# A change to a kernel

A Trainium2 kernel in Tile for eight cores. Each change is traced through the code before it is run; then its result is given, and at the end why.

## The inputs

From the reference program:

~~~python
D_MODEL = 1024
BATCH = 1
SEQ = 256
DEPTH = 2
N_MIXERS = 2
DIFF_HEAD_DIM = 64
DIFF_HEADS = D_MODEL // (2 * DIFF_HEAD_DIM)
MOBA_HEAD_DIM = 64
MOBA_HEADS = D_MODEL // MOBA_HEAD_DIM
MOBA_BLOCK = 256
MOBA_TOPK = 3
Q_BLOCK = 128
MOBA_Q_CHUNK = 16
D_FF = 2816
N_EXPERTS = 8
TOP_K_EXPERTS = 2
D_EXPERT = 3584
NORM_EPS = 1e-6
SUBLN_EPS = 1e-5
N_DIFF_LAYERS = (DEPTH + 1) // 2
N_MOBA_LAYERS = DEPTH // 2
kernel_name = 'hybrid_diffattn_moba_moe_trunk'
_drawn_inputs = setup_float32
def setup_float32(seed: int = 0) -> dict:
    key = jax.random.key(0)
    ks = jax.random.split(key, 18)
    D = D_MODEL
    nrm = jax.random.normal
    return {
        'x': nrm(ks[0], (BATCH, SEQ, D), jnp.float32),
        'norm_mix': 1.0 + 0.02 * nrm(ks[1], (DEPTH, D), jnp.float32),
        'norm_ffn': 1.0 + 0.02 * nrm(ks[2], (DEPTH, D), jnp.float32),
        'diff_w_qkv': nrm(ks[3], (N_DIFF_LAYERS, D, 3 * D), jnp.float32) * D ** -0.5,
        'diff_w_o': nrm(ks[4], (N_DIFF_LAYERS, D, D), jnp.float32) * D ** -0.5,
        'diff_lambda': 0.1 * nrm(ks[5], (N_DIFF_LAYERS, 4, DIFF_HEAD_DIM), jnp.float32),
        'diff_subln': 1.0 + 0.02 * nrm(ks[6], (N_DIFF_LAYERS, 2 * DIFF_HEAD_DIM), jnp.float32),
        'moba_w_qkv': nrm(ks[7], (N_MOBA_LAYERS, D, 3 * D), jnp.float32) * D ** -0.5,
        'moba_w_o': nrm(ks[8], (N_MOBA_LAYERS, D, D), jnp.float32) * D ** -0.5,
        'ffn_w_gate': nrm(ks[9], (N_DIFF_LAYERS, D, D_FF), jnp.float32) * D ** -0.5,
        'ffn_w_up': nrm(ks[10], (N_DIFF_LAYERS, D, D_FF), jnp.float32) * D ** -0.5,
        'ffn_w_down': nrm(ks[11], (N_DIFF_LAYERS, D_FF, D), jnp.float32) * D_FF ** -0.5,
        'moe_router': nrm(ks[12], (N_MOBA_LAYERS, D, N_EXPERTS), jnp.float32) * D ** -0.5,
        'moe_w_gate': nrm(ks[13], (N_MOBA_LAYERS, N_EXPERTS, D, D_EXPERT), jnp.float32) * D ** -0.5,
        'moe_w_up': nrm(ks[14], (N_MOBA_LAYERS, N_EXPERTS, D, D_EXPERT), jnp.float32) * D ** -0.5,
        'moe_w_down': nrm(ks[15], (N_MOBA_LAYERS, N_EXPERTS, D_EXPERT, D), jnp.float32) * D_EXPERT ** -0.5,
        'final_norm': 1.0 + 0.02 * nrm(ks[16], (D,), jnp.float32),
    }
def setup_float32(seed=0):
    import zlib
    import numpy as np
    out = dict(_drawn_inputs(seed))
    spreads = {}
    factors = {}
    for name, (base, spread) in spreads.items():
        noise = np.random.default_rng([zlib.crc32(name.encode()), seed]).standard_normal(out[name].shape)
        drawn = base * np.exp(spread * noise) if base else spread * noise
        out[name] = __import__('jax').numpy.asarray(drawn.astype(out[name].dtype))
    for name, factor in factors.items():
        out[name] = (out[name] * factor).astype(out[name].dtype)
    return out
def setup_inputs():
    return {k: jnp.asarray(v).astype(jnp.bfloat16) for k, v in setup_float32(0).items()}
~~~

## The kernel

This version passes the check below. Parts that the changes do not touch are left out, as marked.

~~~python
import math
import numpy as np
import concourse.bass as bass
from concourse import mybir
BF = mybir.dt.bfloat16
F16 = mybir.dt.float16
F32 = mybir.dt.float32
I32 = mybir.dt.int32
U32 = mybir.dt.uint32
OP = mybir.AluOpType
AF = mybir.ActivationFunctionType
AX = mybir.AxisListType
GROUPS = [list(range(8))]
ALL = ("core_a", "core_b", "hbm")
NEG = -1.0e30
LAM_INIT = 0.8 - 0.6 * math.exp(0.0)
def input_shard_spec():
    return {
        "diff_w_o": (None, None, ALL),
        "moba_w_o": (None, None, ALL),
        "ffn_w_gate": (None, None, ALL),
        "ffn_w_up": (None, None, ALL),
        "ffn_w_down": (None, ALL, None),
        "moe_w_gate": (None, None, None, "hbm"),
        "moe_w_up": (None, None, None, "hbm"),
        "moe_w_down": (None, None, "hbm", None),
    }
def _alibi_table():
    t = np.zeros((8, 2, 3, 256), np.float16)
    pos = np.arange(256, dtype=np.float64)
    s8 = 2.0 ** (-8.0 * np.arange(1, 9) / 8)
    s16 = 2.0 ** (-8.0 * np.arange(1, 17) / 16)
    for c in range(8):
        for j, s in enumerate((s8[c], s16[2 * c], s16[2 * c + 1])):
            v = s * pos
            hi = v.astype(np.float16)
            t[c, 0, j] = hi
            t[c, 1, j] = (v - hi.astype(np.float64)).astype(np.float16)
    return t.reshape(8, 2, 768)
def kernel(tc, ins, outs):
    nc = tc.nc
    V, S, T, G = nc.vector, nc.scalar, nc.tensor, nc.gpsimd
# ... lines 43 to 46 left out
    def after(dma, inst):
        tc.add_manual_dep(
            dma.ins,
            inst.ins.name,
            mybir.DependencyInfo(mybir.DependencyClass.Sync, mybir.DependencyReason.DATA),
            reason="load order",
        )
    def load(out, in_, gate=None):
        d = nc.sync.dma_start(out=out, in_=in_)
        if gate is not None:
            after(d, gate)
        return d
    with tc.sbuf_pool(name="main", bufs=1) as P:
        wg = P.tile([128, 2, 8, 1792], BF, name="wg")
        wu = P.tile([128, 2, 8, 1792], BF, name="wu")
        wd0 = P.tile([128, 14, 1024], BF, name="wd0")
        with tc.sbuf_pool(name="ov", bufs=1) as OV, tc.sbuf_pool(name="hp", bufs=1) as H, tc.sbuf_pool(name="ep", bufs=1) as E, tc.sbuf_pool(name="small", bufs=1) as Q:
            x = OV.tile([128, 2, 1024], BF, name="x", offset=0)
            u0 = OV.tile([128, 8, 256], F16, name="u0", offset=4096)
            wq0 = OV.tile([128, 8, 384], BF, name="wq0", offset=8192)
            wfg = OV.tile([128, 8, 352], F16, name="wfg", offset=14336)
            wfu = OV.tile([128, 8, 352], F16, name="wfu", offset=14336 + 5632)
            wo0 = OV.tile([128, 8, 128], BF, name="wo0", offset=25600)
            wfd = H.tile([128, 3, 1024], BF, name="wfd", offset=0)
            wq1 = H.tile([128, 8, 384], F16, name="wq1", offset=6144)
            wo1 = H.tile([128, 8, 128], BF, name="wo1", offset=12288)
            _body(nc, tc, ins, outs, V, S, T, G, pid, alibi, pidt, after, load, P, OV, H, E, Q, locals())
def _body(nc, tc, ins, outs, V, S, T, G, pid, alibi, pidt, after, load, P, OV, H, E, Q, L):
# ... lines 75 to 77 left out
    def C(shape, dt, name):
        return P.tile(shape, dt, name=name)
    for t in range(2):
        load(x[:, t, :], ins["x"][0][t * 128 : (t + 1) * 128, :])
    grow = E.tile([32, 128], BF, name="grow", offset=8192)
# ... lines 83 to 85 left out
    def qkv_load(dst, w, gate=None):
        for j in range(3):
            load(
                dst[:, :, j * 128 : (j + 1) * 128],
                w[:, bass.ds(pid * 128 + j * 1024, 128)].rearrange("(k p) f -> p k f", p=128),
                gate,
            )
# ... lines 93 to 98 left out
    lamr = E.tile([128, 256], BF, name="lamr", offset=2048)
# ... lines 100 to 102 left out
    xr = OV.tile([128, 2, 128], BF, name="xr", offset=28160)
# ... lines 104 to 112 left out
    for n in range(2):
        load(gfb[:, 64 * n : 64 * n + 64], ins["final_norm"][bass.ds(pid * 64 + 512 * n, 64)].partition_broadcast(128))
    e0 = nc.sync.snap(pid // 2)
    ex = (bass.ds(e0, 1), bass.ds(nc.sync.snap(7 - e0), 1))
    WG = [ins["moe_w_gate"][0, e].rearrange("a (k p) f -> p (a k) f", p=128) for e in ex]
    WU = [ins["moe_w_up"][0, e].rearrange("a (k p) f -> p (a k) f", p=128) for e in ex]
    WD = [ins["moe_w_down"][0, e].rearrange("a (k p) f -> p (a k) f", p=128) for e in ex]
    queue = []
    def enqueue(o, i):
        queue.append((o, i))
    def more(n, gate):
        for _ in range(min(n, len(queue))):
            o, i = queue.pop(0)
            load(o, i, gate)
    for j in range(3):
        src = ins["moba_w_qkv"][0][:, bass.ds(pid * 128 + j * 1024, 128)].rearrange("(k p) f -> p k f", p=128)
        for h in range(2):
            k = slice(4 * h, 4 * h + 4)
            enqueue(wq1[:, k, j * 128 : (j + 1) * 128].bitcast(BF), src[:, k, :])
    src = ins["moba_w_o"][0].rearrange("(k p) f -> p k f", p=128)
    for h in range(2):
        enqueue(wo1[:, 4 * h : 4 * h + 4, :], src[:, 4 * h : 4 * h + 4, :])
    for e in range(2):
        for c in range(7):
            c = slice(c * 256, (c + 1) * 256)
            for sb, dr in ((wg, WG), (wu, WU)):
                for k in (slice(0, 4), slice(4, 8)):
                    enqueue(sb[:, e, k, c], dr[e][:, k, c])
        if e == 0:
            for q in range(4):
                c = slice(q * 256, (q + 1) * 256)
                for i, j in ((0, 4), (4, 8), (8, 11), (11, 14)):
                    enqueue(wd0[:, i:j, c], WD[0][:, i:j, c])
    onesf = C([128, 128], F32, "onesf")
    V.memset(onesf[:], 1.0)
    zb = C([128, 512], BF, "zb")
    V.memset(zb[:], 0.0)
    onesb = C([128, 128], BF, "onesb")
    V.memset(onesb[:], 1.0)
    m05 = C([128, 2], F32, "m05")
    V.memset(m05[:], -0.5)
    idf = C([128, 128], F32, "idf")
    G.affine_select(idf[:], onesf[:], pattern=[[1, 128]], compare_op=OP.is_equal, fill=0.0, base=0, channel_multiplier=-1)
    idb = C([128, 128], BF, "idb")
    S.copy(idb[:], idf[:])
    id16 = C([128, 128], F16, "id16")
    S.copy(id16[:], idf[:])
    mneg = C([128, 128], BF, "mneg")
    G.memset(mneg[:], 0.0)
# ... lines 162 to 168 left out
    vz = E.tile([128, 2, 2, 128], F16, name="vz", offset=11264)
    iot = OV.tile([128, 256], F16, name="iot", offset=27648)
# ... lines 171 to 174 left out
    def late_constants():
        V.memset(vz[:], 0.0)
        V.memset(meanb[:], 1.0 / 1024.0)
        G.iota(iot[:], pattern=[[1, 256]], base=-1024, channel_multiplier=0, allow_small_or_imprecise_dtypes=True)
        G.affine_select(ut[:], onesb[:], pattern=[[1, 128]], compare_op=OP.is_gt, fill=0.0, base=0, channel_multiplier=-1)
        V.tensor_scalar(out=m1024[:], in0=idf[:], scalar1=-1024.0, scalar2=None, op0=OP.mult)
    def rcols(ms, eps, name):
        r = Q.tile([128, 2], F32, name=name)
        if eps is not None:
            t = Q.tile([128, 2], F32, name=name + "t")
            V.tensor_scalar(out=t[:], in0=ms, scalar1=eps, scalar2=None, op0=OP.add)
            ms = t[:]
        G.tensor_tensor(out=r[:], in0=ms, in1=m05[:], op=OP.pow)
        return r
    def exchange(src, dst, **kw):
        with tc.collective(replica_groups=GROUPS, shared_outs=[dst], sems=1) as cc:
            (r,) = cc.sems
            inc = cc.remote_dma_broadcast_einops(dst, src, remote_sem=r, **kw)
            sent = G.memset(gate[:], 0.0)
            cc.wait_inc(r, inc, acquire=[dst])
        return sent
    def gather(src, dst):
        return exchange(src, dst, repeat="R p f -> S p R f")
    def ebuf(name, off, pool=OV):
        return pool.tile([128, 8, 256], F16, name=name, offset=off)
    with tc.psum_pool(name="ps", bufs=7) as PS, tc.manual_schedule(engines={mybir.EngineType.PE, mybir.EngineType.Pool}):
        def bank(shape=(128, 512), dt=F32):
            return PS.tile(list(shape), dt, name="bank", tag="bank", bufs=7)
        wps = PS.tile([128, 512], F32, name="wps", tag="wps", bufs=1)
        def warm(n):
            for _ in range(n):
                T.matmul(wps[:, 0:256], lhsT=zb[:, 0:128], rhs=zb[:, 0:256], start=True, stop=True)
        def rrow(rc):
            dg = E.tile([128, 2, 128], F32, name="dg", offset=10240)
            pr = bank()
            for t in range(2):
                V.tensor_scalar(out=dg[:, t, :], in0=idf[:], scalar1=rc[:, t : t + 1], scalar2=None, op0=OP.mult)
            for t in range(2):
                T.matmul(pr[:, t * 128 : (t + 1) * 128], lhsT=onesf[:], rhs=dg[:, t, :], start=True, stop=True)
            rb = Q.tile([128, 256], F32, name="rb", tag="rb")
            S.copy(rb[:], pr[:, 0:256])
            return rb[:]
        def squares(hall, off):
            sq = OV.tile([128, 8, 256], BF, name="sq", offset=off)
            V.tensor_tensor(out=sq[:, 0:3, :], in0=hall[:, 0:3, :], in1=hall[:, 0:3, :], op=OP.mult)
            S.activation(sq[:, 5:8, :], hall[:, 5:8, :], AF.Square)
            V.tensor_tensor(out=sq[:, 3:5, :], in0=hall[:, 3:5, :], in1=hall[:, 3:5, :], op=OP.mult)
            return sq
        def means(sq):
            pr = bank()
            for t in range(2):
                for k in range(8):
                    T.matmul(
                        pr[:, t : t + 1], lhsT=sq[:, k, t * 128 : (t + 1) * 128], rhs=meanb[:, 0:1],
                        start=(k == 0), stop=(k == 7),
                    )
            ms = Q.tile([128, 2], F32, name="ms", tag="ms", bufs=2)
            V.tensor_scalar(out=ms[:], in0=pr[:, 0:2], scalar1=1e-6, scalar2=None, op0=OP.add)
            return ms
        warm(9)
        pg = bank([128, 32], BF)
        T.transpose(pg[:, 0:32], grow[:], idb[0:32, 0:32])
        gT = C([128, 32], F32, "gT")
        V.tensor_copy(gT[:], pg[:, 0:32])
        ss0 = Q.tile([128, 2], F32, name="ss0")
        pt = [bank([128, 2, 256], BF) for _ in range(4)]
        for t in range(2):
            junk = E.tile([128, 1024], BF, name="junk", offset=4096 + 2048 * t)
            S.activation(junk[:], x[:, t, :], AF.Square, scale=1.0 / 32.0, accum_out=ss0[:, t : t + 1])
            for k in range(8):
                T.transpose(pt[k // 2][:, k % 2, t * 128 : (t + 1) * 128], x[:, t, k * 128 : (k + 1) * 128], idb[:])
        for k in range(8):
            if k in (3, 5, 7):
                S.activation(u0[:, k, :], pt[k // 2][:, k % 2, :], AF.Copy, scale=gT[:, k : k + 1])
            else:
                V.tensor_scalar(out=u0[:, k, :], in0=pt[k // 2][:, k % 2, :], scalar1=gT[:, k : k + 1], scalar2=None, op0=OP.mult)
        rc0 = rcols(ss0[:], 1e-6, "rc0")
        lp = E.tile([128, 2, 64], F32, name="lp", offset=0)
        l4 = lamr[:].rearrange("p (a b c) -> p a b c", a=2, b=2)
        V.tensor_tensor(out=lp[:], in0=l4[:, :, 0, :], in1=l4[:, :, 1, :], op=OP.mult)
        ls = Q.tile([128, 2], F32, name="ls")
        V.tensor_reduce(out=ls[:], in_=lp[:], axis=AX.X, op=OP.add)
        le = Q.tile([128, 2], F32, name="le")
        S.activation(le[:], ls[:], AF.Exp)
        nlam = C([128, 1], F32, "nlam")
        V.tensor_tensor(out=nlam[:], in0=le[:, 1:2], in1=le[:, 0:1], op=OP.subtract)
        V.tensor_scalar(out=nlam[:], in0=nlam[:], scalar1=-LAM_INIT, scalar2=None, op0=OP.add)
        subs = C([128, 1], F32, "subs")
        V.tensor_scalar(out=subs[:], in0=subl[:], scalar1=1.0 - LAM_INIT, scalar2=None, op0=OP.mult)
        def fold(dst, src, gcol, gate):
            for k in range(8):
                i = V.tensor_scalar(out=dst[:, k, :], in0=src[:, k, :], scalar1=gT[:, gcol + k : gcol + k + 1], scalar2=None, op0=OP.mult)
                after(i, gate)
        def project(hall, w, j, out):
            for k in range(8):
                T.matmul(out, lhsT=w[:, k, j * 128 : (j + 1) * 128], rhs=hall[:, k, :], start=(k == 0), stop=(k == 7))
        def attention(hall, w, norm, pair, kbi, ooff, pace):
# ... lines 272 to 280 left out
            kT = E.tile([128, 256], F16, name="kT", offset=4096)
# ... lines 282 to 286 left out
            v = E.tile([128, 2, 128], F16, name="v", offset=4608)
# ... lines 288 to 293 left out
            aT = E.tile([128, 2, 2, 256], F16, name="aT", offset=0)
# ... lines 295 to 303 left out
            for qt in range(2):
                nk = 128 * (qt + 1)
                nm = Q.tile([128, 2], F32, name="nm", tag="nm", bufs=2)
                i = V.tensor_reduce(out=nm[:], in_=sc[qt][:, :, 0:nk], axis=AX.X, op=OP.max, negate=True)
                more(pace[1 + qt], i)
                p.append(E.tile([128, 2, 256], F16, name="p", offset=2048 + 1024 * qt))
                dr.append(E.tile([128, 2, 128], F16, name="dr", offset=5120 + 512 * qt))
                for i in range(2):
                    sm = Q.tile([128, 1], F32, name="sm", tag="sm", bufs=4)
                    S.activation(p[qt][:, i, 0:nk], sc[qt][:, i, 0:nk], AF.Exp, bias=nm[:, i : i + 1], accum_out=sm[:])
                    rs = Q.tile([128, 1], F32, name="rs", tag="rs", bufs=4)
# ... lines 315 to 342 left out
            oT = Q.tile([128, 256], F16, name="oT", tag="snd", bufs=2)
            if pair:
                last = V.tensor_copy(oT[:], po_[0][:, 0:256])
            else:
                so = Q.tile([128, 2], F32, name="so")
                on = E.tile([128, 2, 128], F16, name="on", offset=4096)
                do = E.tile([128, 2, 128], F16, name="do", offset=5120)
                for t in range(2):
                    c = slice(t * 128, (t + 1) * 128)
                    jk = Q.tile([128, 128], BF, name="jk", tag="jk", bufs=2)
# ... lines 353 to 367 left out
        oall, ev, sent = attention(u0, wq0, lambda: (rc0, rrow(rc0)), False, 0, 0, (0, 0, 2, 1))
# ... lines 369 to 378 left out
        h1s = Q.tile([128, 256], F16, name="h1s", tag="snd", bufs=2)
        V.tensor_copy(h1s[:], ph[:, 0:256])
        h1T = E.tile([128, 256], F32, name="h1T", offset=6144)
        S.copy(h1T[:], ph[:, 0:256])
        hall = ebuf("h1all", 4096)
        sent = gather(h1s[:], hall[:])
        more(5, sent)
        warm(12)
        sq = squares(hall, 8192)
        aF = OV.tile([128, 3, 256], F16, name="aF", offset=12288)
# ... lines 389 to 402 left out
        for f in range(3):
            m = 128 if f < 2 else 96
            z = E.tile([128, 256], F32, name="z", offset=1024 * (f % 2))
            th = E.tile([128, 256], F32, name="th", offset=2048 + 1024 * (f % 2))
            V.tensor_tensor(out=z[0:m, :], in0=gu[f][0:m, 0, :], in1=rb1[0:m, :], op=OP.mult)
            S.activation(th[0:m, :], z[0:m, :], AF.Tanh, scale=0.5)
            V.scalar_tensor_tensor(out=th[0:m, :], in0=th[0:m, :], scalar=1.0, in1=z[0:m, :], op0=OP.add, op1=OP.mult)
            V.scalar_tensor_tensor(out=aF[0:m, f, :], in0=th[0:m, :], scalar=0.5, in1=gu[f][0:m, 1, :], op0=OP.mult, op1=OP.mult)
        warm(6)
        fs = ebuf("fs", 0)
        for b in range(4):
            pd = bank([128, 2, 256])
            for j in range(2):
                n = 2 * b + j
                for f in range(3):
                    m = 128 if f < 2 else 96
                    T.matmul(pd[:, j, :], lhsT=wfd[0:m, f, n * 128 : (n + 1) * 128], rhs=aF[0:m, f, :], start=(f == 0), stop=(f == 2))
            if b % 2 == 0:
                S.copy(fs[:, 2 * b : 2 * b + 2, :], pd[:])
            else:
                ev = V.tensor_copy(fs[:, 2 * b : 2 * b + 2, :], pd[:])
        fr = ebuf("fr", 8192)
        sent = exchange(fs[:], fr[:], rearrange="R p S f -> S p R f")
        more(3, sent)
        fold(wq1, wq1[:].bitcast(BF), 8, ev)
        fold(wr, wr[:].bitcast(BF), 24, ev)
        warm(12)
        ph = bank()
        for r in range(8):
            T.matmul(ph[:, 0:256], lhsT=id16[:], rhs=fr[:, r, :], start=(r == 0), stop=(r == 7))
        ft = E.tile([128, 256], F32, name="ft", offset=7168)
        V.tensor_tensor(out=ft[:], in0=ph[:, 0:256], in1=rb1, op=OP.mult)
        h2s = Q.tile([128, 256], F16, name="h2s", tag="snd", bufs=2)
        ev = V.tensor_tensor(out=h2s[:], in0=ft[:], in1=h1T[:], op=OP.add)
        hall = ebuf("h2all", 4096)
        sent = gather(h2s[:], hall[:])
        more(10, sent)
        h2T = E.tile([128, 256], F32, name="h2T", offset=8192)
        G.tensor_tensor(out=h2T[:], in0=ft[:], in1=h1T[:], op=OP.add)
        warm(12)
        sq = squares(hall, 8192)
        def norm1():
            ms = means(sq)
            rc = rcols(ms[:], None, "rc2")
            return rc, rrow(rc)
        oall, ev, sent = attention(hall, wq1, norm1, True, 1, 0, (4, 2, 2, 1))
        more(3, sent)
        warm(11)
        ph = bank()
        for k in range(8):
            T.matmul(ph[:, 0:256], lhsT=wo1[:, k, :], rhs=oall[:, k, :], start=(k == 0), stop=(k == 7))
        h3s = Q.tile([128, 256], F16, name="h3s", tag="snd", bufs=2)
        V.tensor_tensor(out=h3s[:], in0=ph[:, 0:256], in1=h2T[:], op=OP.add)
        h3all = ebuf("h3all", 14336)
        sent = gather(h3s[:], h3all[:])
        more(99, sent)
        gu = [bank([128, 2, 256]) for _ in range(3)]
        for t_ in gu:
            V.memset(t_[:], 0.0)
        warm(9)
        pl = bank([128, 2, 8])
        for t in range(2):
            for k in range(8):
                T.matmul(pl[:, t, :], lhsT=h3all[:, k, t * 128 : (t + 1) * 128], rhs=wr[:, k, :], start=(k == 0), stop=(k == 7))
        m8 = Q.tile([128, 2, 8], F32, name="m8")
        i8 = Q.tile([128, 2, 8], U32, name="i8")
        lg = Q.tile([128, 2, 8], F32, name="lg")
        V.tensor_copy(lg[:], pl[:])
        for t in range(2):
            V.max_with_indices(m8[:, t, :], i8[:, t, :], lg[:, t, :])
        i2 = Q.tile([128, 2, 2], F32, name="i2")
        V.tensor_copy(i2[:], i8[:, :, 0:2])
        eq = Q.tile([128, 2, 2, 2], F32, name="eq")
        for e in range(2):
            V.tensor_scalar(out=eq[:, :, e, :], in0=i2[:], scalar1=pidc[:, e : e + 1], scalar2=None, op0=OP.is_equal)
        sq = OV.tile([128, 8, 256], BF, name="sq", offset=22528)
        S.activation(sq[:, 3:8, :], h3all[:, 3:8, :], AF.Square)
        V.tensor_tensor(out=sq[:, 0:3, :], in0=h3all[:, 0:3, :], in1=h3all[:, 0:3, :], op=OP.mult)
        selb = Q.tile([128, 2, 2], BF, name="selb")
        V.tensor_tensor(out=selb[:], in0=eq[:, :, :, 0], in1=eq[:, :, :, 1], op=OP.add)
        ptok = [bank([128, 8, 128], F16), bank([128, 8, 128], F16)]
        for k in range(8):
            for t in range(2):
                T.transpose(ptok[t][:, k, :], h3all[:, k, t * 128 : (t + 1) * 128], id16[:])
        pp = bank([128, 3, 2])
        T.matmul(pp[:, 0, :], lhsT=ut[:], rhs=selb[:, 0, :], start=True, stop=False)
        T.matmul(pp[:, 0, :], lhsT=m1024[:], rhs=selb[:, 0, :], start=False, stop=True)
        T.matmul(pp[:, 1, :], lhsT=onesb[:], rhs=selb[:, 0, :], start=True, stop=False)
        T.matmul(pp[:, 1, :], lhsT=ut[:], rhs=selb[:, 1, :], start=False, stop=False)
        T.matmul(pp[:, 1, :], lhsT=m1024[:], rhs=selb[:, 1, :], start=False, stop=True)
        T.matmul(pp[:, 2, :], lhsT=onesb[:], rhs=selb[:, 0, :], start=True, stop=False)
        T.matmul(pp[:, 2, :], lhsT=onesb[:], rhs=selb[:, 1, :], start=False, stop=True)
        ms = means(sq)
        rc3 = rcols(ms[:], None, "rc3")
        warm(4)
        pos = Q.tile([128, 3, 2], F32, name="pos")
        V.tensor_copy(pos[:], pp[:])
        cnt = Q.tile([128, 3, 2], I32, name="cnt")
        V.tensor_scalar(out=cnt[:, 0, :], in0=pos[:, 2, :], scalar1=1.0, scalar2=None, op0=OP.max)
        c2 = Q.tile([128, 2], F32, name="c2")
        V.tensor_scalar(out=c2[:], in0=pos[:, 2, :], scalar1=128.5, scalar2=None, op0=OP.is_gt)
        V.tensor_scalar(out=cnt[:, 1, :], in0=c2[:], scalar1=128.0, scalar2=1.0, op0=OP.mult, op1=OP.max)
        V.tensor_scalar(out=cnt[:, 2, :], in0=c2[:], scalar1=256.0, scalar2=1.0, op0=OP.mult, op1=OP.max)
        Pm = OV.tile([128, 2, 2, 256], BF, name="Pm", offset=12288)
        for t in range(2):
            for e in range(2):
                V.tensor_scalar(out=Pm[:, t, e, :], in0=iot[:], scalar1=pos[:, t, e : e + 1], scalar2=None, op0=OP.is_equal)
        shp, shp2 = [], ([], [])
        for e in range(2):
            shp.append(T.shape_register(e))
            T.move_shape([shp[e]], [[(1, T.value_load(cnt[0:1, 0, e : e + 1], min_val=1, max_val=256))]])
        vshp, sshp = [V.shape_register(e) for e in range(2)], [S.shape_register(e) for e in range(2)]
        def width(eng, reg, e):
            eng.move_shape([reg[e]], [[(1, eng.value_load(cnt[0:1, 0, e : e + 1], min_val=1, max_val=256))]])
        width(V, vshp, 0)
        width(S, sshp, 1)
        h3k = C([128, 2, 2, 64], F16, "h3k")
        blk = T.snap(T.partition_id() // 2)
        off = V.snap((V.partition_id() % 2) * 64)
        pr = bank([128, 2, 2, 128], F16)
        for n in range(2):
            for t in range(2):
                T.transpose(pr[:, n, t, :], h3all[:, bass.ds(blk + 4 * n, 1), t * 128 : (t + 1) * 128].rearrange("p a b -> p (a b)"), id16[:])
        V.tensor_copy(h3k[:], pr[:, :, :, bass.ds(off, 64)])
        ut16 = OV.tile([128, 2, 8, 128], BF, name="utok", offset=8192)
        for h in range(2):
            c = slice(4 * h, 4 * h + 4)
            V.tensor_scalar(out=ut16[:, 0, c, :], in0=ptok[0][:, c, :], scalar1=rc3[:, 0:1], scalar2=None, op0=OP.mult)
            S.activation(ut16[:, 1, c, :], ptok[1][:, c, :], AF.Copy, scale=rc3[:, 1:2])
        xT = [E.tile([128, 8, 256], BF, name="xT", offset=4096 * e) for e in range(2)]
        for k in range(8):
            px = bank([128, 2, 256])
            for e in range(2):
                for t in range(2):
                    T.matmul(px[:, e, :].shape_from_register(shp[e]), lhsT=ut16[:, t, k, :], rhs=Pm[:, t, e, :].shape_from_register(shp[e]), start=(t == 0), stop=(t == 1))
            V.tensor_scalar(out=xT[0][:, k, :].shape_from_register(vshp[0]), in0=px[:, 0, :].shape_from_register(vshp[0]), scalar1=gT[:, 24 + k : 25 + k], scalar2=None, op0=OP.mult)
            S.activation(xT[1][:, k, :].shape_from_register(sshp[1]), px[:, 1, :].shape_from_register(sshp[1]), AF.Copy, scale=gT[:, 24 + k : 25 + k])
        dl = Q.tile([128, 2], F32, name="dl")
        V.tensor_tensor(out=dl[:], in0=m8[:, :, 1], in1=m8[:, :, 0], op=OP.subtract)
        V.tensor_tensor(out=dl[:], in0=dl[:], in1=rc3[:], op=OP.mult)
        ed = Q.tile([128, 2], F32, name="ed")
        S.activation(ed[:], dl[:], AF.Exp)
        w1 = Q.tile([128, 2], F32, name="w1")
        V.tensor_scalar(out=w1[:], in0=ed[:], scalar1=1.0, scalar2=None, op0=OP.add)
        V.reciprocal(out=w1[:], in_=w1[:])
        gt = Q.tile([128, 2, 2], F32, name="gt")
        for t in range(2):
            V.scalar_tensor_tensor(out=gt[:, t, :], in0=eq[:, t, :, 1], scalar=ed[:, t : t + 1], in1=eq[:, t, :, 0], op0=OP.mult, op1=OP.add)
            V.tensor_scalar(out=gt[:, t, :], in0=gt[:, t, :], scalar1=w1[:, t : t + 1], scalar2=None, op0=OP.mult)
        Pg = E.tile([128, 2, 2, 256], BF, name="Pg", offset=10240)
        for t in range(2):
            for e in range(2):
                V.tensor_scalar(out=Pg[:, t, e, :], in0=iot[:], scalar1=pos[:, t, e : e + 1], scalar2=gt[:, t, e : e + 1], op0=OP.is_equal, op1=OP.mult)
        wd1 = OV.tile([128, 14, 1024], BF, name="wd1", offset=0)
        for q in range(4):
            c = slice(q * 256, (q + 1) * 256)
            for i, j in ((0, 14),) if q < 2 else ((0, 7), (7, 14)) if q == 2 else ((0, 7), (7, 11), (11, 14)):
                enqueue(wd1[:, i:j, c], WD[1][:, i:j, c])
        more(99, sent)
        width(S, sshp, 0)
        width(V, vshp, 1)
        s2 = []
        for e in range(2):
            for j in range(2):
                shp2[j].append(T.shape_register(2 + 2 * j + e))
                T.move_shape([shp2[j][e]], [[(1, T.value_load(cnt[0:1, 1 + j, e : e + 1], min_val=1, max_val=128 << j))]])
            s2.append(S.shape_register(2 + e))
            S.move_shape([s2[e]], [[(1, S.value_load(cnt[0:1, 2, e : e + 1], min_val=1, max_val=256))]])
        hT = [H.tile([128, 14, 256], BF, name="hT", offset=7168 * e) for e in range(2)]
        turn = [0]
        def gbank():
            turn[0] += 1
            return gu[turn[0] % 3]
        def expert_up(e):
            for f in range(14):
                b = gbank()
                c = slice(f * 128, (f + 1) * 128)
                for j, w in enumerate((wg, wu)):
                    for k in range(8):
                        T.matmul(b[:, j, :].shape_from_register(shp[e]), lhsT=w[:, e, k, c], rhs=xT[e][:, k, :].shape_from_register(shp[e]), start=(k == 0), stop=(k == 7))
                s = E.tile([128, 256], F32, name="gs", offset=8192 + 1024 * (f % 2))
                S.activation(s[:], b[:, 0, :], AF.Silu)
                V.tensor_tensor(out=hT[e][:, f, :], in0=b[:, 1, :], in1=s[:], op=OP.mult)
                yield f
        due = []
        def later(n, fn):
            due.append((n, fn))
        def run(n):
            while due and due[0][0] <= n:
                due.pop(0)[1]()
        def expert_down(e, wd, yst, ysb, done):
            acc = {}
            def turned(n):
                if n % 2 == 0:
                    acc["a"] = bank([128, 256])
                    acc["b"] = bank([128, 256])
                ya, yb, st = acc["a"], acc["b"], yst[n % 4]
                c = slice((n % 2) * 128, (n % 2) * 128 + 128)
                T.matmul(ya[:, c], lhsT=st[:, 0:128], rhs=idb[:], start=True, stop=True)
                T.matmul(yb[:, c].shape_from_register(shp2[0][e]), lhsT=st[:, 128:256], rhs=idb[:].shape_from_register(shp2[0][e]), start=True, stop=True)
                if n % 2:
                    c = slice((n // 2) * 256, (n // 2) * 256 + 256)
                    V.tensor_copy(ysb[:, 0, c], ya[:])
                    S.activation(ysb[:, 1, c].shape_from_register(s2[e]), yb[:].shape_from_register(s2[e]), AF.Copy)
            for n in range(8):
                y = gbank()[:, 0, :].shape_from_register(shp[e])
                for f in range(14):
                    T.matmul(y, lhsT=wd[:, f, n * 128 : (n + 1) * 128], rhs=hT[e][:, f, :].shape_from_register(shp[e]), start=(f == 0), stop=(f == 13))
                if n % 2:
                    V.tensor_scalar(out=yst[n % 4][:].shape_from_register(vshp[e]), in0=gu[turn[0] % 3][:, 0, :].shape_from_register(vshp[e]), scalar1=1.0, scalar2=None, op0=OP.mult)
                else:
                    S.activation(yst[n % 4][:].shape_from_register(sshp[e]), gu[turn[0] % 3][:, 0, :].shape_from_register(sshp[e]), AF.Copy)
                run(n)
                later(n + 1, lambda n=n: turned(n))
                if n % 2 and done:
                    later(n + 2, lambda n=n: done(n // 2))
            run(99)
        for f in expert_up(0):
            if f == 6:
                PgT = Q.tile([128, 2, 2, 256], BF, name="PgT")
                for ee in range(2):
                    pt = bank([128, 2, 256], BF)
                    for cc in range(2):
                        for t in range(2):
                            T.transpose(pt[:, cc, t * 128 : (t + 1) * 128], Pg[:, t, ee, cc * 128 : (cc + 1) * 128], idb[:])
                    V.tensor_copy(PgT[:, ee, :, :], pt[:])
        yst = [E.tile([128, 256], BF, name="yst", offset=10240 + 512 * i) for i in range(4)]
        for y_ in yst:
            V.memset(y_[:], 0.0)
        ysb = [E.tile([128, 2, 1024], BF, name="ysb", offset=0)]
# ... lines 633 to 635 left out
        ysb.append(E.tile([128, 2, 1024], BF, name="ysb", offset=4096))
# ... lines 637 to 639 left out
        def finish_half(n, orc):
            for t in range(2):
                po = bank()
                T.matmul(po[:, 0:64], lhsT=id16[:], rhs=h3k[:, n, t, :], start=True, stop=False)
                for r in range(8):
                    T.matmul(po[:, 0:64], lhsT=id16[:], rhs=orc[:, r, t * 64 : t * 64 + 64], start=False, stop=(r == 7))
                jk = Q.tile([128, 128], BF, name="jk", tag="jk", bufs=2)
                i = 2 * n + t
                S.activation(jk[:, 0:64], po[:, 0:64], AF.Square, accum_out=sv[:, 2 * t + n : 2 * t + n + 1])
                V.tensor_tensor(out=fv[:, i * 64 : i * 64 + 64], in0=po[:, 0:64], in1=gfb[:, 64 * n : 64 * n + 64], op=OP.mult)
        snd = [E.tile([128, 8, 2, 64], F16, name="snd_o", offset=8192), H.tile([128, 8, 2, 64], F16, name="snd_o", offset=0)]
        orc = [H.tile([128, 8, 128], F16, name="orc", offset=2048 + 2048 * n) for n in range(2)]
        def combine(q):
            n, c = q // 2, slice(q * 256, (q + 1) * 256)
            for t in range(2):
                po, tok = bank([128, 256]), slice(t * 128, (t + 1) * 128)
                for e in range(2):
                    T.matmul(po[:], lhsT=PgT[:, e, 0, tok], rhs=ysb[e][:, 0, c], start=(e == 0), stop=False)
                    T.matmul(
                        po[:].shape_from_register(shp2[1][e]), lhsT=PgT[:, e, 1, tok],
                        rhs=ysb[e][:, 1, c].shape_from_register(shp2[1][e]), start=False, stop=(e == 1),
                    )
                d = snd[n][:, (q % 2) * 4 : (q % 2) * 4 + 4, t, :]
                src = po[:].rearrange("p (s f) -> p s f", f=64)
                if t == 0:
                    V.tensor_copy(d, src)
                else:
                    S.copy(d, src)
            if q % 2:
                exchange(snd[n][:].rearrange("p s t f -> p s (t f)"), orc[n][:], rearrange="R p S f -> S p R f")
        expert_down(1, wd1, yst, ysb[1], combine)
        warm(3)
        finish_half(0, orc[0])
        warm(6)
        finish_half(1, orc[1])
        fall = E.tile([128, 8, 132], F32, name="fall", offset=0)
        gather(fin[:], fall[:])
        sf = Q.tile([128, 2], F32, name="sf")
        V.tensor_reduce(out=sf[:], in_=fall[:, :, 128:132].rearrange("p r (t n) -> p t r n", n=2), axis=AX.XY, op=OP.add)
        sm_ = Q.tile([128, 2], F32, name="sfm")
        V.tensor_scalar(out=sm_[:], in0=sf[:], scalar1=1.0 / 1024.0, scalar2=1e-6, op0=OP.mult, op1=OP.add)
        rcf = rcols(sm_[:], None, "rcf")
        ob = H.tile([128, 2, 2, 8, 64], BF, name="ob", offset=7168)
        fo = fall[:, :, 0:128].bitcast(F16).rearrange("p r (n t f) -> p t n r f", n=2, t=2)
        V.tensor_scalar(out=ob[:, 0, :, :, :], in0=fo[:, 0, :, :, :], scalar1=rcf[:, 0:1], scalar2=None, op0=OP.mult)
        S.activation(ob[:, 1, 0, :, :], fo[:, 1, 0, :, :], AF.Copy, scale=rcf[:, 1:2])
        V.tensor_scalar(out=ob[:, 1, 1, :, :], in0=fo[:, 1, 1, :, :], scalar1=rcf[:, 1:2], scalar2=None, op0=OP.mult)
# ... lines 687 to 689 left out
~~~

## The check

Each version is built for the chip and then run in the instruction-level simulator with its race detector on. The run must end, and the outputs must be finite and agree with the reference within bounds. A version can fail by a data race, a semaphore race, a deadlock, NaN or inf, wrong values, a read of memory that it has not written, or a refusal by the build. The simulator fills memory that was never written with NaN and refuses most reads of bytes that still belong to an earlier tile. Tile gives a tile its slot at its first write; tiles of one tag take their slots in the order in which the code first writes them, while other ready work may be reordered; a deadlock over slots is found when the kernel is built.

## Change 1, to the kernel above

~~~diff
--- before.py
+++ after.py
@@ -149,6 +149,8 @@
     V.memset(zb[:], 0.0)
     onesb = C([128, 128], BF, "onesb")
     V.memset(onesb[:], 1.0)
+    ebase = C([128, 2], F32, "ebase")
+    V.memset(ebase[:], math.e)
     m05 = C([128, 2], F32, "m05")
     V.memset(m05[:], -0.5)
     idf = C([128, 128], F32, "idf")
@@ -201,6 +203,8 @@
         def bank(shape=(128, 512), dt=F32):
             return PS.tile(list(shape), dt, name="bank", tag="bank", bufs=7)
         wps = PS.tile([128, 512], F32, name="wps", tag="wps", bufs=1)
+        blk = T.snap(T.partition_id() // 2)
+        off = V.snap((V.partition_id() % 2) * 64)
         def warm(n):
             for _ in range(n):
                 T.matmul(wps[:, 0:256], lhsT=zb[:, 0:128], rhs=zb[:, 0:256], start=True, stop=True)
@@ -447,6 +451,8 @@
             return rc, rrow(rc)
         oall, ev, sent = attention(hall, wq1, norm1, True, 1, 0, (4, 2, 2, 1))
         more(3, sent)
+        tab = Q.tile([128, 1], F32, name="tab")
+        after(S.activation(tab[:], zb[:, 0:1], AF.Silu), ev)
         warm(11)
         ph = bank()
         for k in range(8):
@@ -460,6 +466,10 @@
         for t_ in gu:
             V.memset(t_[:], 0.0)
         warm(9)
+        sq = OV.tile([128, 8, 256], BF, name="sq", offset=22528)
+        S.activation(sq[:, 5:8, :], h3all[:, 5:8, :], AF.Square)
+        V.tensor_tensor(out=sq[:, 0:3, :], in0=h3all[:, 0:3, :], in1=h3all[:, 0:3, :], op=OP.mult)
+        G.tensor_tensor(out=sq[:, 3:5, :], in0=h3all[:, 3:5, :], in1=h3all[:, 3:5, :], op=OP.mult)
         pl = bank([128, 2, 8])
         for t in range(2):
             for k in range(8):
@@ -470,104 +480,92 @@
         V.tensor_copy(lg[:], pl[:])
         for t in range(2):
             V.max_with_indices(m8[:, t, :], i8[:, t, :], lg[:, t, :])
+        ptok = [bank([128, 8, 128], F16), bank([128, 8, 128], F16)]
+        utok = OV.tile([128, 2, 8, 128], F16, name="utok", offset=8192)
+        def tokens(t):
+            for k in range(8):
+                T.transpose(ptok[t][:, k, :], h3all[:, k, t * 128 : (t + 1) * 128], id16[:])
+            S.copy(utok[:, t, :, :], ptok[t][:])
+        tokens(0)
+        ms = means(sq)
+        rc3 = rcols(ms[:], None, "rc3")
+        tokens(1)
         i2 = Q.tile([128, 2, 2], F32, name="i2")
         V.tensor_copy(i2[:], i8[:, :, 0:2])
         eq = Q.tile([128, 2, 2, 2], F32, name="eq")
         for e in range(2):
             V.tensor_scalar(out=eq[:, :, e, :], in0=i2[:], scalar1=pidc[:, e : e + 1], scalar2=None, op0=OP.is_equal)
-        sq = OV.tile([128, 8, 256], BF, name="sq", offset=22528)
-        S.activation(sq[:, 3:8, :], h3all[:, 3:8, :], AF.Square)
-        V.tensor_tensor(out=sq[:, 0:3, :], in0=h3all[:, 0:3, :], in1=h3all[:, 0:3, :], op=OP.mult)
         selb = Q.tile([128, 2, 2], BF, name="selb")
         V.tensor_tensor(out=selb[:], in0=eq[:, :, :, 0], in1=eq[:, :, :, 1], op=OP.add)
-        ptok = [bank([128, 8, 128], F16), bank([128, 8, 128], F16)]
-        for k in range(8):
-            for t in range(2):
-                T.transpose(ptok[t][:, k, :], h3all[:, k, t * 128 : (t + 1) * 128], id16[:])
         pp = bank([128, 3, 2])
+        T.matmul(pp[:, 2, :], lhsT=onesb[:], rhs=selb[:, 0, :], start=True, stop=False)
+        T.matmul(pp[:, 2, :], lhsT=onesb[:], rhs=selb[:, 1, :], start=False, stop=True)
         T.matmul(pp[:, 0, :], lhsT=ut[:], rhs=selb[:, 0, :], start=True, stop=False)
         T.matmul(pp[:, 0, :], lhsT=m1024[:], rhs=selb[:, 0, :], start=False, stop=True)
         T.matmul(pp[:, 1, :], lhsT=onesb[:], rhs=selb[:, 0, :], start=True, stop=False)
         T.matmul(pp[:, 1, :], lhsT=ut[:], rhs=selb[:, 1, :], start=False, stop=False)
         T.matmul(pp[:, 1, :], lhsT=m1024[:], rhs=selb[:, 1, :], start=False, stop=True)
-        T.matmul(pp[:, 2, :], lhsT=onesb[:], rhs=selb[:, 0, :], start=True, stop=False)
-        T.matmul(pp[:, 2, :], lhsT=onesb[:], rhs=selb[:, 1, :], start=False, stop=True)
-        ms = means(sq)
-        rc3 = rcols(ms[:], None, "rc3")
-        warm(4)
         pos = Q.tile([128, 3, 2], F32, name="pos")
+        cnt = Q.tile([128, 3, 2], I32, name="cnt")
+        V.tensor_scalar(out=cnt[:, 0, :], in0=pp[:, 2, :], scalar1=1.0, scalar2=None, op0=OP.max)
         V.tensor_copy(pos[:], pp[:])
-        cnt = Q.tile([128, 3, 2], I32, name="cnt")
-        V.tensor_scalar(out=cnt[:, 0, :], in0=pos[:, 2, :], scalar1=1.0, scalar2=None, op0=OP.max)
-        c2 = Q.tile([128, 2], F32, name="c2")
-        V.tensor_scalar(out=c2[:], in0=pos[:, 2, :], scalar1=128.5, scalar2=None, op0=OP.is_gt)
-        V.tensor_scalar(out=cnt[:, 1, :], in0=c2[:], scalar1=128.0, scalar2=1.0, op0=OP.mult, op1=OP.max)
-        V.tensor_scalar(out=cnt[:, 2, :], in0=c2[:], scalar1=256.0, scalar2=1.0, op0=OP.mult, op1=OP.max)
-        Pm = OV.tile([128, 2, 2, 256], BF, name="Pm", offset=12288)
-        for t in range(2):
-            for e in range(2):
-                V.tensor_scalar(out=Pm[:, t, e, :], in0=iot[:], scalar1=pos[:, t, e : e + 1], scalar2=None, op0=OP.is_equal)
         shp, shp2 = [], ([], [])
-        for e in range(2):
-            shp.append(T.shape_register(e))
-            T.move_shape([shp[e]], [[(1, T.value_load(cnt[0:1, 0, e : e + 1], min_val=1, max_val=256))]])
         vshp, sshp = [V.shape_register(e) for e in range(2)], [S.shape_register(e) for e in range(2)]
         def width(eng, reg, e):
             eng.move_shape([reg[e]], [[(1, eng.value_load(cnt[0:1, 0, e : e + 1], min_val=1, max_val=256))]])
-        width(V, vshp, 0)
-        width(S, sshp, 1)
+        Pm = OV.tile([128, 2, 2, 256], F16, name="Pm", offset=12288)
+        xT = [E.tile([128, 8, 256], BF, name="xT", offset=4096 * e) for e in range(2)]
+        def select(e):
+            for t in range(2):
+                V.tensor_scalar(out=Pm[:, t, e, :], in0=iot[:], scalar1=pos[:, t, e : e + 1], scalar2=rc3[:, t : t + 1], op0=OP.is_equal, op1=OP.mult)
+            shp.append(T.shape_register(e))
+            width(T, shp, e)
+            width(V, vshp, e)
+            width(S, sshp, e)
+            for k in range(8):
+                px = bank([128, 256])
+                for t in range(2):
+                    T.matmul(px[:].shape_from_register(shp[e]), lhsT=utok[:, t, k, :], rhs=Pm[:, t, e, :].shape_from_register(shp[e]), start=(t == 0), stop=(t == 1))
+                if k % 2:
+                    S.activation(xT[e][:, k, :].shape_from_register(sshp[e]), px[:].shape_from_register(sshp[e]), AF.Copy, scale=gT[:, 24 + k : 25 + k])
+                else:
+                    V.tensor_scalar(out=xT[e][:, k, :].shape_from_register(vshp[e]), in0=px[:].shape_from_register(vshp[e]), scalar1=gT[:, 24 + k : 25 + k], scalar2=None, op0=OP.mult)
+        select(0)
+        ed = Q.tile([128, 2], F32, name="ed")
+        gt = Q.tile([128, 2, 2], F32, name="gt")
+        Pg = E.tile([128, 2, 2, 256], BF, name="Pg", offset=10240)
         h3k = C([128, 2, 2, 64], F16, "h3k")
-        blk = T.snap(T.partition_id() // 2)
-        off = V.snap((V.partition_id() % 2) * 64)
-        pr = bank([128, 2, 2, 128], F16)
-        for n in range(2):
-            for t in range(2):
-                T.transpose(pr[:, n, t, :], h3all[:, bass.ds(blk + 4 * n, 1), t * 128 : (t + 1) * 128].rearrange("p a b -> p (a b)"), id16[:])
-        V.tensor_copy(h3k[:], pr[:, :, :, bass.ds(off, 64)])
-        ut16 = OV.tile([128, 2, 8, 128], BF, name="utok", offset=8192)
-        for h in range(2):
-            c = slice(4 * h, 4 * h + 4)
-            V.tensor_scalar(out=ut16[:, 0, c, :], in0=ptok[0][:, c, :], scalar1=rc3[:, 0:1], scalar2=None, op0=OP.mult)
-            S.activation(ut16[:, 1, c, :], ptok[1][:, c, :], AF.Copy, scale=rc3[:, 1:2])
-        xT = [E.tile([128, 8, 256], BF, name="xT", offset=4096 * e) for e in range(2)]
-        for k in range(8):
-            px = bank([128, 2, 256])
+        s2 = []
+        def gates():
+            dl = Q.tile([128, 2], F32, name="dl")
+            V.tensor_tensor(out=dl[:], in0=m8[:, :, 1], in1=m8[:, :, 0], op=OP.subtract)
+            V.tensor_tensor(out=dl[:], in0=dl[:], in1=rc3[:], op=OP.mult)
+            G.tensor_tensor(out=ed[:], in0=ebase[:], in1=dl[:], op=OP.pow)
+            w1 = Q.tile([128, 2], F32, name="w1")
+            V.tensor_scalar(out=w1[:], in0=ed[:], scalar1=1.0, scalar2=None, op0=OP.add)
+            V.reciprocal(out=w1[:], in_=w1[:])
+            for t in range(2):
+                V.scalar_tensor_tensor(out=gt[:, t, :], in0=eq[:, t, :, 1], scalar=ed[:, t : t + 1], in1=eq[:, t, :, 0], op0=OP.mult, op1=OP.add)
+                V.tensor_scalar(out=gt[:, t, :], in0=gt[:, t, :], scalar1=w1[:, t : t + 1], scalar2=None, op0=OP.mult)
+            for t in range(2):
+                for e in range(2):
+                    V.tensor_scalar(out=Pg[:, t, e, :], in0=iot[:], scalar1=pos[:, t, e : e + 1], scalar2=gt[:, t, e : e + 1], op0=OP.is_equal, op1=OP.mult)
+            pr = bank([128, 2, 2, 128], F16)
+            for n in range(2):
+                for t in range(2):
+                    T.transpose(pr[:, n, t, :], h3all[:, bass.ds(blk + 4 * n, 1), t * 128 : (t + 1) * 128].rearrange("p a b -> p (a b)"), id16[:])
+            V.tensor_copy(h3k[:], pr[:, :, :, bass.ds(off, 64)])
+            c2 = Q.tile([128, 2], F32, name="c2")
+            V.tensor_scalar(out=c2[:], in0=pos[:, 2, :], scalar1=128.5, scalar2=None, op0=OP.is_gt)
+            for j in range(2):
+                V.tensor_scalar(out=cnt[:, 1 + j, :], in0=c2[:], scalar1=128.0 * (1 + j), scalar2=1.0, op0=OP.mult, op1=OP.max)
+        def second_tiles():
             for e in range(2):
-                for t in range(2):
-                    T.matmul(px[:, e, :].shape_from_register(shp[e]), lhsT=ut16[:, t, k, :], rhs=Pm[:, t, e, :].shape_from_register(shp[e]), start=(t == 0), stop=(t == 1))
-            V.tensor_scalar(out=xT[0][:, k, :].shape_from_register(vshp[0]), in0=px[:, 0, :].shape_from_register(vshp[0]), scalar1=gT[:, 24 + k : 25 + k], scalar2=None, op0=OP.mult)
-            S.activation(xT[1][:, k, :].shape_from_register(sshp[1]), px[:, 1, :].shape_from_register(sshp[1]), AF.Copy, scale=gT[:, 24 + k : 25 + k])
-        dl = Q.tile([128, 2], F32, name="dl")
-        V.tensor_tensor(out=dl[:], in0=m8[:, :, 1], in1=m8[:, :, 0], op=OP.subtract)
-        V.tensor_tensor(out=dl[:], in0=dl[:], in1=rc3[:], op=OP.mult)
-        ed = Q.tile([128, 2], F32, name="ed")
-        S.activation(ed[:], dl[:], AF.Exp)
-        w1 = Q.tile([128, 2], F32, name="w1")
-        V.tensor_scalar(out=w1[:], in0=ed[:], scalar1=1.0, scalar2=None, op0=OP.add)
-        V.reciprocal(out=w1[:], in_=w1[:])
-        gt = Q.tile([128, 2, 2], F32, name="gt")
-        for t in range(2):
-            V.scalar_tensor_tensor(out=gt[:, t, :], in0=eq[:, t, :, 1], scalar=ed[:, t : t + 1], in1=eq[:, t, :, 0], op0=OP.mult, op1=OP.add)
-            V.tensor_scalar(out=gt[:, t, :], in0=gt[:, t, :], scalar1=w1[:, t : t + 1], scalar2=None, op0=OP.mult)
-        Pg = E.tile([128, 2, 2, 256], BF, name="Pg", offset=10240)
-        for t in range(2):
-            for e in range(2):
-                V.tensor_scalar(out=Pg[:, t, e, :], in0=iot[:], scalar1=pos[:, t, e : e + 1], scalar2=gt[:, t, e : e + 1], op0=OP.is_equal, op1=OP.mult)
-        wd1 = OV.tile([128, 14, 1024], BF, name="wd1", offset=0)
-        for q in range(4):
-            c = slice(q * 256, (q + 1) * 256)
-            for i, j in ((0, 14),) if q < 2 else ((0, 7), (7, 14)) if q == 2 else ((0, 7), (7, 11), (11, 14)):
-                enqueue(wd1[:, i:j, c], WD[1][:, i:j, c])
-        more(99, sent)
-        width(S, sshp, 0)
-        width(V, vshp, 1)
-        s2 = []
-        for e in range(2):
-            for j in range(2):
-                shp2[j].append(T.shape_register(2 + 2 * j + e))
-                T.move_shape([shp2[j][e]], [[(1, T.value_load(cnt[0:1, 1 + j, e : e + 1], min_val=1, max_val=128 << j))]])
-            s2.append(S.shape_register(2 + e))
-            S.move_shape([s2[e]], [[(1, S.value_load(cnt[0:1, 2, e : e + 1], min_val=1, max_val=256))]])
+                for j in range(2):
+                    shp2[j].append(T.shape_register(2 + 2 * j + e))
+                    T.move_shape([shp2[j][e]], [[(1, T.value_load(cnt[0:1, 1 + j, e : e + 1], min_val=1, max_val=128 << j))]])
+                s2.append(S.shape_register(2 + e))
+                S.move_shape([s2[e]], [[(1, S.value_load(cnt[0:1, 2, e : e + 1], min_val=1, max_val=256))]])
         hT = [H.tile([128, 14, 256], BF, name="hT", offset=7168 * e) for e in range(2)]
         turn = [0]
         def gbank():
@@ -618,7 +616,11 @@
                     later(n + 2, lambda n=n: done(n // 2))
             run(99)
         for f in expert_up(0):
-            if f == 6:
+            if f == 1:
+                select(1)
+            if f == 2:
+                gates()
+            if f == 7:
                 PgT = Q.tile([128, 2, 2, 256], BF, name="PgT")
                 for ee in range(2):
                     pt = bank([128, 2, 256], BF)
@@ -626,6 +628,14 @@
                         for t in range(2):
                             T.transpose(pt[:, cc, t * 128 : (t + 1) * 128], Pg[:, t, ee, cc * 128 : (cc + 1) * 128], idb[:])
                     V.tensor_copy(PgT[:, ee, :, :], pt[:])
+                wd1 = OV.tile([128, 14, 1024], BF, name="wd1", offset=0)
+                for q in range(4):
+                    c = slice(q * 256, (q + 1) * 256)
+                    for i, j in ((0, 14),) if q < 2 else ((0, 7), (7, 14)) if q == 2 else ((0, 7), (7, 11), (11, 14)):
+                        enqueue(wd1[:, i:j, c], WD[1][:, i:j, c])
+                more(99, None)
+            if f == 12:
+                second_tiles()
         yst = [E.tile([128, 256], BF, name="yst", offset=10240 + 512 * i) for i in range(4)]
         for y_ in yst:
             V.memset(y_[:], 0.0)
~~~

### Trace

1. The diff, hunk by hunk.
- `ebase`: [128,2] fp32 constant of e in pool P.
- `blk` (PE register) and `off` (Vector register) are snapped at the start of the PSUM section.
- `tab`: a [128,1] Silu of `zb[:, 0:1]`, ordered after `ev`.
- `sq` (OV 22528) moves ahead of `pl`; its planes 3:5 go to Pool.
- `tokens(t)` fills `ptok[t]` and copies it raw to `utok` (F16, OV 8192). The groups of `pp` are reordered. `cnt` plane 0 is read from PSUM. `Pm` becomes F16 and carries `rc3`. `select(e)` builds `xT[e]` per expert with `px` of [128,256].
- `gates()` holds the gate weights, `Pg`, `h3k` and `cnt` planes 1 and 2. `second_tiles()` holds the `shp2` and `s2` registers.
- In `expert_up(0)`: `select(1)` at f=1, `gates()` at f=2, `PgT` and the `wd1` loads at f=7, `second_tiles()` at f=12.

2. Is `ebase` written and legal? `V.memset(ebase[:], math.e)` fills it long before `G.tensor_tensor(out=ed[:], in0=ebase[:], in1=dl[:], op=OP.pow)`. All three operands are [128,2] fp32 in SBUF, so Pool never touches PSUM. `rcols` issues the same form. `dl` is (second − first maximum) × rc3, at most zero, so e^dl lies in (0,1] and `1 + ed` is safe for the reciprocal. Values hold.

3. Does the early snap change a value? `blk` is partition_id // 2 and `off` is (partition_id % 2) × 64, both constant per core. Each is a snapped value, not a bare register. For core 5: blk 2, n=1 gives plane 6 of 8, and off=64 gives 64:128 of 128. In range.

4. `tab` reads `zb`, memset earlier; nobody reads `tab`, so it only preloads a table. Is `after(S.activation(...), ev)` a possible cycle? `ev` comes from the attention that has already been traced, whose setting line is left out. The dependency points backwards, and `fold` already uses `after` on a compute instruction. No cycle arises from printed lines. Growth of SBUF is two tiny tiles; the total cannot be formed.

5. `sq`: ScalarE writes 5:8, VectorE 0:3, Pool 3:5, so all 8 planes are covered before `means(sq)`. Bytes 22528–26624 lie clear of `h3all` (14336–18432) and `iot` (27648–28160). Pool follows `gather`'s `cc.wait_inc(r, inc, acquire=[dst])` in its manual order, and its inputs are SBUF F16. Then `rcols` puts the Pool pow behind it, needing `ms` from VectorE. Could that Pool order block? VectorE's `ms` needs `means` on PE, which needs the Pool square, earlier in Pool's order. It does not close on itself.

6. PSUM slots, out of 7 for `bank`. `gu` holds 3. In order of first writes on PE: `pl` is the 4th, `ptok[0]` the 5th, the `means` tile the 6th, `ptok[1]` the 7th. `pp` then needs a free slot: `pl` is freed by `V.tensor_copy(lg[:], pl[:])`, which waits for nothing beyond `pl`. The `means` tile is freed by `ms` and each `ptok` by its `S.copy`. `selb`, which `pp` needs, rests on `lg` and `pidc`. Is there a wait loop through ScalarE? `S.copy(utok...)` needs only transposes and the release of the older tile at 8192, whose readers all come earlier. No cycle.

7. `pp` groups share one bank: plane 2, then 0, then 1, each finished before the next starts. The Trainium skill's PSUM page says that a starting matmul clears bits, not data, so finished planes keep their values. Within plane 1: `onesb·sel0 + ut·sel1 − 1024·sel1`, unchanged. `cnt[:, 0, :]` = max(count, 1) as int32, one PSUM input. Both reads of `pp` are VectorE's and follow all of its matmuls.

8. `select(0)` by hand. `Pm[:, t, 0, :] = (iot == pos) * rc3`: the two pointer scalars are both fp32, one dtype as needed. A selected token with rank 3 has pos −1021, which matches `iot` column 3 (base −1024, exact in F16); an unselected one has pos ≥ 0, which matches nothing. The product with raw `utok` gives h3·rc3, formerly applied to `ut16`. Row t uses `rc3[:, t]`, right for tokens t·128+p. Both matmul operands are F16. `px` is 1024 bytes, one bank; k=0 to VectorE, k=1 to ScalarE, k=7 to ScalarE. Widths on PE, Vector and Scalar all come from `cnt[0:1, 0, e]`, so only written columns are read. With four slots for eight `px` tiles, each is freed by its one reader. Fine.

9. `select(1)` at f=1. The generator has by then emitted f=0 and f=1, using `shp[0]` and `xT[0]` only. `xT[1]` occupies 4096–8192; `gs` occupies 8192–10240. `Pm` e=1 planes and `utok` are live still. Does anything read `xT[1]` sooner? Only `expert_up(1)`, whose call is left out but which cannot precede this loop in the printed order. Registers: `shp` index 1 exists then, and both `vshp` and `sshp` are set before `expert_down`, as their earlier separate `width` calls did.

10. `gates()` at f=2. `Pg` occupies 10240–12288, and its reader `PgT` comes at f=7; `yst` takes that range afterwards, released by the transposes. `ed` is written by Pool, then read by VectorE under Tile's semaphore. `cnt` planes 1 and 2 are written here, ahead of `second_tiles()` at f=12, which reads them. The plane 0 loads precede and touch other bytes. `h3k` is written here, read in `finish_half`.

11. `wd1` covers OV 0–28672: over `utok`, `Pm`, `h3all`, `sq` and `iot`. Their last readers are `means(sq)`, `select(1)` (f=1), `Pg` and the `pr` transposes (f=2), all before f=7 in program order. Removing the gate `sent` takes away a wait for an earlier event; the tile release waits remain. Could a blocked sync queue starve someone those releases need? The last of the `wg`, `wu` and `wd0` loads were queued by the `more(99, sent)` after the h3 gather, and the queue was empty by then. So the f=7 loads hold up nothing needed by f=0..7. Seven loads cover all 14 rows for each of the 4 column blocks: 1+1+2+3.

12. `second_tiles()` gives `shp2` and `s2` before `expert_down` uses them. For counts of 128 and 129: c2 is 0 then 1, giving widths 1/1 and 128/256, as before. PE's register ids 2 to 5 stay distinct from 0 and 1.

13. Weighing. No certain fault appears in the traced lines. The riskiest new access is the ungated `wd1` DMA over buffers that were still in use by `select(1)` and `gates()`; it is closed by its position at f=7, after the last reads of `iot`, `utok`, `Pm` and `h3all`, with Tile's releases ordering it. The remaining doubt is in the left-out `attention` lines (what `ev` is) and the exact space total. The forecast is a run that completes with values in bounds.

Verdict before the run: it passes the check (chance of passing: 85 in 100).

### Result

The version was refused by the build.

~~~text
AssertionError: this matmul with shape_from_register operands is refused. Verified on hardware, with 128 partitions in rhs and in out at tile_position (0, 0): bf16 without a perf_mode; fp8 DoubleRow / DoubleRowSwInterleave without is_transpose. Got perf_mode=None, rhs dtype float16, 128 partitions in rhs and 128 in out at (0, 0), is_transpose=false on TRN2
~~~

## Trying a fix

The build names a matmul with `shape_from_register` operands whose `rhs` is float16, without a perf_mode, with 128 partitions in `rhs` and `out` at (0, 0); in that form the verified dtype is bf16. The first such matmul is in `select(0)`: `rhs=Pm[:, t, e, :].shape_from_register(shp[e])`. The change turned `Pm` from BF to F16, and `utok` likewise. A repair can supply a bf16 moving operand while keeping the raw token copy and `rc3` folded into `Pm`. Declaring `Pm` BF does that; `utok` goes back to BF too, so that the matmul has the operand pair that stood before. `iot` stays F16, so ranks still compare exactly. The other printed register-shaped matmuls take `xT`, `hT`, `idb` or `ysb` as `rhs`, all BF.

~~~diff
--- before.py
+++ after.py
@@ -482,5 +482,5 @@
             V.max_with_indices(m8[:, t, :], i8[:, t, :], lg[:, t, :])
         ptok = [bank([128, 8, 128], F16), bank([128, 8, 128], F16)]
-        utok = OV.tile([128, 2, 8, 128], F16, name="utok", offset=8192)
+        utok = OV.tile([128, 2, 8, 128], BF, name="utok", offset=8192)
         def tokens(t):
             for k in range(8):
@@ -514,5 +514,5 @@
         def width(eng, reg, e):
             eng.move_shape([reg[e]], [[(1, eng.value_load(cnt[0:1, 0, e : e + 1], min_val=1, max_val=256))]])
-        Pm = OV.tile([128, 2, 2, 256], F16, name="Pm", offset=12288)
+        Pm = OV.tile([128, 2, 2, 256], BF, name="Pm", offset=12288)
         xT = [E.tile([128, 8, 256], BF, name="xT", offset=4096 * e) for e in range(2)]
         def select(e):
~~~

Both operands in `select` become bf16, the form the message lists as verified, and both tiles keep their byte counts and offsets. The new risk is precision: h3 and `rc3` are now each rounded to bf16, where one product was rounded before, a relative error of at most 1/256 or so, with routing untouched. A second fault hidden by the build refusal, such as in the moved loads or the space total, remains possible but looks unlikely. Chance of passing: 82 in 100.

The patched version was refused by the build.

~~~text
ValueError: Not enough space for pool "small" with 5.84375 kb per partition, max_allocated=0 in MemoryType.SB. There was 5.8125 kb per partition left
Pool allocated at kernel.py:63
~~~

### A second try, on top of the first

The float16 refusal is gone; a second fault that it hid now shows. Pool "small" needs 5.84375 kb per partition where 5.8125 kb is left: 0.03125 kb, or 32 bytes, too much. SBUF tiles are padded to 32 bytes per partition, so `tab` in `Q` adds 32 to the need and `ebase` in `P` takes 32 from what is left; the tiles the change only moved keep their sizes. Taking back either 32 makes the numbers equal. `tab` is the one to place: nothing reads it. Tag "sm" already holds four slots of the same shape, [128, 1] F32, and its printed users belong to `attention`, all earlier in the code. With that tag `tab` needs no slot of its own, while the Silu preload and its order after `ev` stay.

~~~diff
--- before.py
+++ after.py
@@ -452,5 +452,5 @@
         oall, ev, sent = attention(hall, wq1, norm1, True, 1, 0, (4, 2, 2, 1))
         more(3, sent)
-        tab = Q.tile([128, 1], F32, name="tab")
+        tab = Q.tile([128, 1], F32, name="tab", tag="sm", bufs=4)
         after(S.activation(tab[:], zb[:, 0:1], AF.Silu), ev)
         warm(11)
~~~

The need falls by 32 bytes to 5.8125 kb, exactly what is left, so the pool should fit with nothing spare. `tab` waits for the readers of an older `sm` tile, work of a finished attention call, and no printed line takes an `sm` slot later, so no slot deadlock should follow. The remaining risks are an exact fit being refused, the second rounding in `select`, and faults in the moved loads that no simulation has yet reached. Chance of passing: 80 in 100.

The patched version passed the check.

The run confirms that the exact fit is accepted and that both refusals are cured; the patched version was not run on a chip. No order is added beyond one wait of `tab` on an older "sm" slot. The patch gives up F16 for `utok` and `Pm`, so h3 and `rc3` are both rounded. That `utok` had to change is not proven: the message names only `rhs`. Printed lines read `zb` in 256 of its 512 columns, another place for bytes, if the left-out lines agree.

## Why change 1 failed

The rule that decides the first refusal comes from the build's message: a register-shaped matmul is accepted only in the listed forms, and a plain `rhs` is outside that rule. Before the change every printed register-shaped `rhs` was BF, which protected these lines.

The second refusal is a sum. The pools open together in SBUF share one fixed space per partition, and each new tile that neither shares a tag nor is placed by offset over bytes already reserved adds its padded size times its `bufs`, however few bytes it uses. The kernel before the change had room for one more such 32-byte tile but not for two.

On a chip. The build refuses this version, so no program exists and nothing reaches a chip.

The trace in hindsight. Step 8 went wrong at its closing "Fine." Its sentence "Both matmul operands are F16." is true of the code, and is the fact that the build refuses. The step checked values, the two pointer scalars, bank size, widths and slots, but took float16 as legal without treating the register-shaped form as a separate instruction form. The diff shows `Pm` going from BF to F16 under the same `.shape_from_register(shp[e])`. In the printed passing kernel F16 `rhs` operands such as `aF[0:m, f, :]` and `fr[:, r, :]` have plain shapes. That pattern marked the operand as untried, though the exact rule appears only in the message.

Step 4 counted "two tiny tiles" and left the total open, and step 13 kept it as a doubt. The doubt was justified: the left-out lines hide the total, so only the build could settle it, but two new tiles with no space freed called for a lower chance.

Step 5 gives a wrong reason for the Pool square: `cc.wait_inc` by default executes nothing in Pool's order, and the square waits because it reads `h3all`, the buffer named in `acquire=[dst]`; its conclusion stands. Step 13's "No certain fault appears" falls with step 8.

To carry over. When a change alters the dtype of a matmul's `rhs` that carries `shape_from_register`, check that the new dtype is one the builder accepts for that form; a plain matmul with the same dtype elsewhere in the kernel is no evidence for it. Count each new SBUF tile that takes a slot of its own at its padded size, and where the total cannot be formed, let that doubt lower the forecast.
